# A change to a kernel

A Trainium2 kernel in raw Bass. Each change is traced through the code before it is run; then its result is given, and at the end why.

## The inputs

From the reference program:

~~~python
D_MODEL = 2048
BATCH = 1
SEQ = 256
DEPTH = 2
CHUNK = 64
N_MIXERS = 2
N_ATTN_LAYERS = (DEPTH + 1) // 2
N_GLA_LAYERS = DEPTH // 2
DIFF_HEAD_DIM = 128
DIFF_HEADS = D_MODEL // (2 * DIFF_HEAD_DIM)
Q_BLOCK = 128
GLA_HEADS = 4
GLA_KEY_DIM = D_MODEL // 2
GLA_VAL_DIM = D_MODEL
GLA_DK = GLA_KEY_DIM // GLA_HEADS
GLA_DV = GLA_VAL_DIM // GLA_HEADS
GLA_GATE_RANK = 16
GLA_GATE_TAU = 16.0
D_FF = 4 * D_MODEL
DN_ALPHA = (2.0 * DEPTH) ** 0.25
DN_BETA = (8.0 * DEPTH) ** -0.25
LN_EPS = 1e-5
RMS_EPS = 1e-6
kernel_name = "hybrid_diffattn_gla_deepnorm_encoder"
_drawn_inputs = setup_inputs
def setup_inputs(seed: int = 0) -> dict:
    key = jax.random.key(seed)
    ks = jax.random.split(key, 20)
    D = D_MODEL
    NA, NG = N_ATTN_LAYERS, N_GLA_LAYERS
    def nrm(k, shape, scale):
        return jax.random.normal(k, shape, jnp.float32) * scale
    x = nrm(ks[0], (BATCH, SEQ, D), 1.0)
    qk_cols = 4 * DIFF_HEADS * DIFF_HEAD_DIM
    v_cols = 2 * DIFF_HEADS * DIFF_HEAD_DIM
    attn_w_qkv = jnp.concatenate(
        [nrm(ks[1], (NA, D, qk_cols), D ** -0.5),
         nrm(ks[2], (NA, D, v_cols), D ** -0.5 * DN_BETA)], axis=-1)
    attn_w_o = nrm(ks[3], (NA, v_cols, D), v_cols ** -0.5 * DN_BETA)
    attn_lambda = nrm(ks[4], (NA, 4, DIFF_HEAD_DIM), 0.1)
    attn_subln = 1.0 + nrm(ks[5], (NA, 2 * DIFF_HEAD_DIM), 0.01)
    gla_w_in = jnp.concatenate(
        [nrm(ks[6], (NG, D, 2 * GLA_KEY_DIM), D ** -0.5),
         nrm(ks[7], (NG, D, GLA_VAL_DIM), D ** -0.5 * DN_BETA),
         nrm(ks[8], (NG, D, GLA_VAL_DIM), D ** -0.5),
         nrm(ks[9], (NG, D, GLA_GATE_RANK), D ** -0.5)], axis=-1)
    gla_w_gk2 = nrm(ks[10], (NG, GLA_GATE_RANK, GLA_KEY_DIM), GLA_GATE_RANK ** -0.5)
    gla_b_gk = nrm(ks[11], (NG, GLA_KEY_DIM), 0.01)
    gla_norm = 1.0 + nrm(ks[12], (NG, GLA_DV), 0.01)
    gla_w_o = nrm(ks[13], (NG, GLA_VAL_DIM, D), GLA_VAL_DIM ** -0.5 * DN_BETA)
    mlp_w1 = nrm(ks[14], (DEPTH, D, D_FF), D ** -0.5 * DN_BETA)
    mlp_w2 = nrm(ks[15], (DEPTH, D_FF, D), D_FF ** -0.5 * DN_BETA)
    ln_g = 1.0 + nrm(ks[16], (DEPTH, 2, D), 0.01)
    ln_b = nrm(ks[17], (DEPTH, 2, D), 0.01)
    return {"x": x,
            "attn_w_qkv": attn_w_qkv, "attn_w_o": attn_w_o,
            "attn_lambda": attn_lambda, "attn_subln": attn_subln,
            "gla_w_in": gla_w_in, "gla_w_gk2": gla_w_gk2, "gla_b_gk": gla_b_gk,
            "gla_norm": gla_norm, "gla_w_o": gla_w_o,
            "mlp_w1": mlp_w1, "mlp_w2": mlp_w2,
            "ln_g": ln_g, "ln_b": ln_b}
def setup_inputs(seed=0):
    import zlib
    import numpy as np
    out = dict(_drawn_inputs(seed))
    spreads = {}
    factors = {'attn_subln': 8.0, 'gla_b_gk': 8.0, 'gla_norm': 8.0, 'ln_g': 2.692, 'ln_b': 2.732}
    for name, (base, spread) in spreads.items():
        noise = np.random.default_rng([zlib.crc32(name.encode()), seed]).standard_normal(out[name].shape)
        drawn = base * np.exp(spread * noise) if base else spread * noise
        out[name] = __import__('jax').numpy.asarray(drawn.astype(out[name].dtype))
    for name, factor in factors.items():
        out[name] = (out[name] * factor).astype(out[name].dtype)
    return out
~~~

## The kernel

This version passes the check below. Parts that the changes do not touch are left out, as marked.

~~~python
import math
from contextlib import ExitStack
import concourse.bass as bass
from concourse import mybir
F32 = mybir.dt.float32
F32R = mybir.dt.float32r
ALU = mybir.AluOpType
ACT = mybir.ActivationFunctionType
AX_X = mybir.AxisListType.X
P = 128
D = 2048
SEQ = 256
TB = SEQ // P
KT = D // P
COLS = 512
TILES = 4
KPT = KT // TILES
QUARTERS = D // COLS
DEPTH = 2
FF = 4 * D
CHUNKS = FF // D
CHUNK = 64
N_CHUNKS = SEQ // CHUNK
HEADS = 8
DH = 128
PAIRS = HEADS // 2
LAM_INIT = 0.8 - 0.6 * math.exp(-0.3 * 0)
Q_SCALE = DH ** -0.5
MASKED = -3.0e38
GLA_HEADS = 4
KEY = D // 2
DK = KEY // GLA_HEADS
DKT = DK // P
DV = D // GLA_HEADS
RANK = 16
TAU = 16.0
GLA_Q_SCALE = DK ** -0.5
ALPHA = (2.0 * DEPTH) ** 0.25
LN_EPS = 1e-5
RMS_EPS = 1e-6
G_WO = 3 * PAIRS
G_MLP = [G_WO + QUARTERS, 0]
G_GLA = G_MLP[0] + 8 * CHUNKS
G_VR = G_GLA + 4
G_GWO = G_VR + 2 * GLA_HEADS
G_MLP[1] = G_GWO + QUARTERS
N_GROUPS = G_MLP[1] + 8 * CHUNKS
COLS_MLP = [2 * PAIRS, 2 * PAIRS + 4 * CHUNKS + 4]
COLS_GLA = 2 * PAIRS + 4 * CHUNKS
RES_MLP = [QUARTERS, 2 * QUARTERS + 4 * CHUNKS]
RES_GWO = QUARTERS + 4 * CHUNKS
ROWS_WO = PAIRS
ROWS_MLP = [ROWS_WO + QUARTERS, 0]
ROWS_VR = ROWS_MLP[0] + 4 * CHUNKS
ROWS_GWO = ROWS_VR + 2 * GLA_HEADS
ROWS_MLP[1] = ROWS_GWO + QUARTERS
LN_BANKS = (5, 6, 7)
def build(nc, x, attn_w_qkv, attn_w_o, attn_lambda, attn_subln, gla_w_in, gla_w_gk2, gla_b_gk,
          gla_norm, gla_w_o, mlp_w1, mlp_w2, ln_g, ln_b, out):
    ctx = ExitStack()
    with ctx:
        def sb(name, shape, dt=F32):
            return ctx.enter_context(nc.sbuf_tensor(name, shape, dt))
        def sem(name):
            return ctx.enter_context(nc.semaphore(name))
        raw = sb("raw", [P, TILES, KPT, COLS])
        hi = sb("hi", [P, TILES, KPT, COLS], F32R)
        lo = sb("lo", [P, TILES, KPT, COLS], F32R)
        X = sb("X", [P, KT, 2, SEQ], F32R)
# ... lines 70 to 73 left out
        F = nc.alloc_sbuf_tensor_at("F", [P, KT, 2, SEQ], F32R, offset=f_at)
        G = nc.alloc_sbuf_tensor_at("G", [P, GLA_HEADS, DKT, 4, SEQ], F32, offset=f_at)
        G_QD, G_KI, G_D, G_R = range(4)
# ... lines 77 to 95 left out
        def part(at, *dims):
            n = math.prod(dims)
            v = work[:, at:at + n]
            if len(dims) == 1:
                return v
            names = "abc"[:len(dims)]
            return v.rearrange(f"p ({' '.join(names)}) -> p {' '.join(names)}",
                               **{k: d for k, d in zip(names, dims)})
# ... lines 104 to 135 left out
        ps = ctx.enter_context(nc.psum_tensor("ps", [P, 8, COLS], F32))
# ... lines 137 to 145 left out
        lo_ready = sem("lo_ready")
        w_used = sem("w_used")
# ... lines 148 to 157 left out
        x_lo = sem("x_lo")
# ... lines 159 to 215 left out
        w_go = gla_w_o[0].rearrange("(t p) n -> p t n", p=P)
        w_1 = [mlp_w1[m].rearrange("(t p) n -> p t n", p=P) for m in range(DEPTH)]
        w_2 = [mlp_w2[m].rearrange("(t p) n -> p t n", p=P) for m in range(DEPTH)]
        x_rows = x[0].rearrange("(t p) n -> p t n", p=P)
        out_rows = out[0].rearrange("(t p) n -> p t n", p=P)
        def blk(t):
            return slice(t * P, (t + 1) * P)
        def place(L, i):
            return (i % TB, i // TB) if L == 0 else (i // QUARTERS, i % QUARTERS)
        def x_needed(L, j):
            return 2 * j + 2 if L == 0 else 8 * L + QUARTERS + j + 1
        block = ctx.enter_context(nc.Block())
        @block.sync
        def _(sp):
            def load_group(g, w, col, row=0):
                for j in range(TILES):
                    sp.wait_ge(lo_ready, 4 * g + j - 3)
                    sp.dma_start(raw[:, j], w[:, bass.ds(row + KPT * j, KPT), bass.ds(col, COLS)]
                                 ).then_inc(raw_full[j], 16)
            for q in range(QUARTERS):
                c = slice(q * COLS, (q + 1) * COLS)
                for t in range(TB):
                    sp.dma_start(res[:, t, c], x_rows[:, t, c]).then_inc(x_loaded[q], 16)
                sp.dma_start(raw[:, q], w_qkv[:, KPT * q:KPT * (q + 1), 0:COLS]).then_inc(raw_full[q], 16)
            load_group(1, w_qkv, D)
            with sp.Fori(0, PAIRS - 1) as c:
                load_group(3 * c + 2, w_qkv, 2 * D + COLS * c)
                load_group(3 * c + 3, w_qkv, COLS * c + COLS)
                load_group(3 * c + 4, w_qkv, COLS * c + (D + COLS))
            load_group(3 * PAIRS - 1, w_qkv, 2 * D + COLS * (PAIRS - 1))
            with sp.Fori(0, QUARTERS) as q:
                load_group(q + G_WO, w_o, COLS * q)
            def load_mlp(m):
                with sp.Fori(0, CHUNKS) as ch:
                    with sp.Fori(0, QUARTERS) as q:
                        load_group(8 * ch + q + G_MLP[m], w_1[m], D * ch + COLS * q)
                    with sp.Fori(0, QUARTERS) as q:
                        load_group(8 * ch + q + (G_MLP[m] + 4), w_2[m], COLS * q, KT * ch)
            load_mlp(0)
            with sp.Fori(0, 4) as q:
                load_group(q + G_GLA, w_in, COLS * q)
            with sp.Fori(0, GLA_HEADS) as h:
                load_group(2 * h + G_VR, w_in, COLS * h + 2 * KEY)
                load_group(2 * h + (G_VR + 1), w_in, COLS * h + (2 * KEY + D))
            with sp.Fori(0, QUARTERS) as q:
                load_group(q + G_GWO, w_go, COLS * q)
            load_mlp(1)
            for i in range(TB * QUARTERS):
                t, q = place(4, i)
                c = slice(q * COLS, (q + 1) * COLS)
                sp.wait_ge(ln_quarter, 8 * 3 + i + 1)
                sp.dma_start(out_rows[:, t, c], res[:, t, c]).then_inc(out_stored, 16)
            sp.wait_ge(out_stored, 16 * TB * QUARTERS)
        @block.gpsimd
        def _(pool):
            def load_gb(layer, i):
                for n, src in enumerate((ln_g, ln_b)):
                    pool.dma_start(ln_gb[:, n, :], src[layer, i].partition_broadcast(P)).then_inc(gb_loaded, 16)
            def scale_residual(L):
                for i in range(TB * QUARTERS):
                    t, q = place(L, i)
                    pool.wait_ge(ln_turned, 8 * L + i + 1)
                    r = res[:, t, q * COLS:(q + 1) * COLS]
                    pool.tensor_scalar(r, r, ALPHA, None, ALU.mult).then_inc(res_scaled, 1)
            def ln_powers(L):
                for t in range(TB):
                    pool.wait_ge(ln_var, 2 * (L - 1) + t + 1)
                    pool.tensor_tensor(ln_rstd[:, t, 1:2], ln_rstd[:, t, 0:1], minus_half[:, 0:1],
                                       ALU.pow).then_inc(ln_pow, 1)
            def rms_power(n, hp):
                pool.wait_ge(ms_ready, n + 1)
                pool.tensor_tensor(rms_rstd[:, hp, 1, :], rms_rstd[:, hp, 0, :], minus_half[:, :],
                                   ALU.pow).then_inc(rms_pow, 1)
            def gla_power(h):
                pool.wait_ge(gms_ready, h + 1)
                pool.tensor_tensor(rms_rstd[:, 0, 1, :], rms_rstd[:, 0, 0, :], minus_half[:, :],
                                   ALU.pow).then_inc(grms_pow, 1)
# ... lines 293 to 324 left out
            def stage_keys(h):
                if not isinstance(h, int) or h:
                    pool.wait_ge(pairs_done, h)
                pool.tensor_copy(part(0, 2048), G[:, bass.ds(h, 1)].rearrange("p h a b c -> p (h a b c)")
                                 ).then_inc(keys_staged, 1)
            def mask_pairs(h):
                pool.wait_ge(pairs_copied, h + 1)
                pool.sem_inc(pairs_seen, 1)
                d = pairT.rearrange("p (b t) -> p b t", t=P)[:, 0::2, :]
                pool.affine_select(out=d, in_=d, compare_op=ALU.is_ge, fill=0.0, base=0,
                                   pattern=[[0, 2], [1, P]], channel_multiplier=-1).then_inc(pairs_masked, 1)
            def gain_r(h):
                for t in range(TB):
                    pool.wait_ge(r_gated, 2 * h + t + 1)
                    pool.tensor_tensor(silu_r[:, t, :], silu_r[:, t, :], gla_gain, ALU.mult).then_inc(r_gained, 1)
# ... lines 340 to 359 left out
        def _(pe):
            def mm(o, w, m, start, stop):
                return pe.matmul(o, w, m, start=start, stop=stop)
            def rows_pass(g, t, acts, after=None, ready=None):
                acc = ps[:, 4 * t, :]
                for j in range(TILES):
                    if t == 0:
                        pe.wait_ge(lo_ready, 4 * g + j + 1)
                        if ready:
                            pe.wait_ge(*ready(j))
                    for k in range(KPT):
                        a = 4 * j + k
                        first, last = a == 0, a == KT - 1
                        mm(acc, acts[:, a, 0, blk(t)], hi[:, j, k, :], first, False)
                        mm(acc, acts[:, a, 0, blk(t)], lo[:, j, k, :], False, False)
                        m = mm(acc, acts[:, a, 1, blk(t)], hi[:, j, k, :], False, last)
                    if t == 1:
                        m.then_inc(w_used, 1)
                    elif j == TILES - 1:
                        m.then_inc(first_block_done, 1)
                    if after and (t, j) in after:
                        after[t, j]()
            def rows_late(g, acts, ready, bank_free, after=None):
                for t, tiles in ((0, (0, 1, 2)), (1, (0, 1, 2)), (0, (3,)), (1, (3,))):
                    for j in tiles:
                        if j == 0:
                            pe.wait_ge(*bank_free[t])
                        if t == 0:
                            pe.wait_ge(lo_ready, 4 * g + j + 1)
                            pe.wait_ge(*ready(j))
                        acc = ps[:, 4 * t, :]
                        for k in range(KPT):
# ... lines 392 to 395 left out
                        if t == 1:
                            m.then_inc(w_used, 1)
                        elif j == TILES - 1:
                            m.then_inc(first_block_done, 1)
                        if after and (t, j) in after:
                            after[t, j]()
            def cols_group(g, par, acts, after=None, ready=None):
                for j in range(TILES):
                    pe.wait_ge(lo_ready, 4 * g + j + 1)
                    if ready:
                        pe.wait_ge(*ready(j))
                    for k in range(KPT):
                        a = 4 * j + k
                        first, last = a == 0, a == KT - 1
                        for i in range(4):
                            acc = ps[:, 4 * par + i, :]
                            if first:
                                mm(acc, hi[:, j, k, blk(i)], acts[:, a, :, :], True, False)
                            m = mm(acc[:, 0:SEQ], lo[:, j, k, blk(i)], acts[:, a, 0, :], False, False)
                            if not first:
                                m = mm(acc, hi[:, j, k, blk(i)], acts[:, a, :, :], False, last)
                        if k == KPT - 1:
                            m.then_inc(w_used, 1)
                        if after and (j, k) in after:
                            after[j, k]()
            def turn_quarter(L, i):
                t, q = place(L, i)
                if L:
                    pe.wait_ge(ln_quarter, 8 * (L - 1) + i + 1)
                elif t == 0:
                    pe.wait_ge(x_loaded[q], 16 * TB)
                if i >= len(LN_BANKS):
                    pe.wait_ge(x_lo, 8 * L + i + 1 - len(LN_BANKS))
                for b in range(QUARTERS):
                    m = pe.transpose(ps[:, LN_BANKS[i % 3], blk(b)], res[:, t, blk(4 * q + b)], ident[:, :])
                m.then_inc(ln_turned, 1)
            def late_quarters(L):
                return {(0, 1): lambda: turn_quarter(L, 5), (1, 0): lambda: turn_quarter(L, 6),
                        (1, 2): lambda: turn_quarter(L, 7)}
            pe.wait_ge(consts_ready, 4)
            for i in range(4):
                turn_quarter(0, i)
            def scores(n, hp, c):
                pe.wait_ge(halves_added, 4 * c + 4)
                if hp:
                    pe.wait_ge(maxes, 4 * n)
                for s in range(2):
                    i = 2 * hp + s
                    mm(ps[:, 1 + s, 0:P], qT[:, i, blk(0)], kT[:, i, blk(0)], True, True)
                    m = mm(ps[:, 1 + s, P:P + SEQ], qT[:, i, blk(1)], kT[:, i, :], True, True)
                m.then_inc(scores_done, 1)
            def turn_mixed(n, hp):
                pe.wait_ge(mixed_ready, n + 1)
                for b in range(3):
                    m = pe.transpose(ps[:, 3 + 4 * hp, blk(b)], mixed[:, blk(b)], ident[:, :])
                m.then_inc(mixed_turned, 1)
            def weigh_values(n, hp, c):
                pe.wait_ge(mixedT_ready, n + 1)
                pe.wait_ge(v_copied, 2 * c + 2)
                o, col = ps[:, 5 + hp, :], slice(hp * SEQ, (hp + 1) * SEQ)
                mm(o[:, 0:SEQ], mixedT[:, hp, blk(0)], v_rows[:, 0, col], True, True)
                mm(o[:, SEQ:], mixedT[:, hp, blk(1)], v_rows[:, 0, col], True, False)
                mm(o[:, SEQ:], mixedT[:, hp, blk(2)], v_rows[:, 1, col], False, True).then_inc(pv_done, 1)
            def turn_output(n, hp):
                pe.wait_ge(o_normed, 2 * n + 2)
                if hp == 0:
                    pe.wait_ge(mixedT_ready, n + 2)
                bank = ps[:, 7 - 2 * hp, :]
                for e in range(2):
                    for t in range(TB):
                        m = pe.transpose(bank[:, e * SEQ + t * P:e * SEQ + (t + 1) * P],
                                         o_norm[:, hp, t, blk(e)], ident[:, :])
                m.then_inc(o_turned, 1)
            def v_group(g, c):
                pe.wait_ge(halves_added, 4 * c + 2)
                rows_pass(g, 0, X, {(0, 1): lambda: scores(2 * c, 0, c)})
                pe.wait_ge(halves_added, 4 * c + 4)
                rows_pass(g, 1, X, {(1, 0): lambda: scores(2 * c + 1, 1, c), (1, 1): lambda: turn_mixed(2 * c, 0)})
            cols_group(0, 0, X, {(0, 1): lambda: turn_quarter(0, 4), (0, 2): lambda: turn_quarter(0, 5),
                                 (1, 0): lambda: turn_quarter(0, 6), (1, 1): lambda: turn_quarter(0, 7)},
                       ready=lambda j: (x_lo, x_needed(0, j)))
            pe.wait_ge(x_lo, 8)
            cols_group(1, 1, X)
            with pe.Fori(0, PAIRS - 1) as c:
                v_group(3 * c + 2, c)
                pe.wait_ge(v_copied, 2 * c + 1)
                pe.wait_ge(maxes, 8 * c + 8)
                pe.wait_ge(mixedT_ready, 2 * c + 1)
                cols_group(3 * c + 3, 0, X, {
                    (0, 3): lambda: (weigh_values(2 * c, 0, c), turn_mixed(2 * c + 1, 1)),
# ... lines 486 to 492 left out
            rows_late(G_WO, F, lambda j: (o_lo, 2 * j + 2), ((v_copied, 2 * c + 1), (v_copied, 2 * c + 2)), {
                (0, 0): lambda: (weigh_values(2 * c, 0, c), turn_mixed(2 * c + 1, 1)),
                (0, 2): lambda: weigh_values(2 * c + 1, 1, c),
                (1, 0): lambda: turn_output(2 * c, 0), (1, 1): lambda: turn_output(2 * c + 1, 1)})
            def out_groups(g0, r0, n, acts):
                with pe.Fori(0, n) as q:
                    pe.wait_ge(res_added, 2 * q + (2 * r0 - 1))
                    rows_pass(q + g0, 0, acts)
                    pe.wait_ge(res_added, 2 * q + 2 * r0)
                    rows_pass(q + g0, 1, acts)
            def last_out_group(g, r, acts, L):
                pe.wait_ge(res_added, 2 * r - 1)
                rows_pass(g, 0, acts)
                pe.wait_ge(res_added, 2 * r)
                if L == 4:
                    rows_pass(g, 1, acts)
                    return
                rows_pass(g, 1, acts, {(1, 1): lambda: (turn_quarter(L, 0), turn_quarter(L, 1)),
                                       (1, 2): lambda: turn_quarter(L, 2), (1, 3): lambda: turn_quarter(L, 3)})
                turn_quarter(L, 4)
            out_groups(G_WO + 1, 1, QUARTERS - 2, F)
            last_out_group(G_WO + 3, 3, F, 1)
            def up_pair(m, L, g, n, r, first):
                pe.wait_ge(res_added, 2 * r - 1)
                pe.wait_ge(halves_added, 2 * n - 2)
                if first:
                    cols_group(g, 0, X, late_quarters(L), lambda j: (x_lo, x_needed(L, j)))
                    pe.wait_ge(x_lo, 8 * L + 8)
                else:
                    cols_group(g, 0, X)
                pe.wait_ge(res_added, 2 * r)
                pe.wait_ge(halves_added, 2 * n)
                cols_group(g + 1, 1, X)
            def down_first(m, ch, g, n, r):
                rows_late(g, F, lambda j: (f_lo, 8 * ch + (32 * m + 2 * j + 2)),
                          ((halves_added, 2 * n - 2), (halves_added, 2 * n)))
            def mlp(m, L):
                g0, n0, r0 = G_MLP[m], COLS_MLP[m], RES_MLP[m]
                up_pair(m, L, g0, n0, r0, True)
                up_pair(m, L, g0 + 2, n0 + 2, r0, False)
                down_first(m, 0, g0 + 4, n0 + 4, r0)
                out_groups(g0 + 5, r0 + 1, 3, F)
                with pe.Fori(1, CHUNKS - 1) as ch:
                    with pe.Fori(0, 2) as p:
                        up_pair(m, L, 8 * ch + 2 * p + g0, 4 * ch + 2 * p + n0, 4 * ch + r0, False)
                    down_first(m, ch, 8 * ch + (g0 + 4), 4 * ch + (n0 + 4), 4 * ch + r0)
                    with pe.Fori(0, 3) as q:
                        pe.wait_ge(res_added, 8 * ch + 2 * q + (2 * r0 + 1))
                        rows_pass(8 * ch + q + (g0 + 5), 0, F)
                        pe.wait_ge(res_added, 8 * ch + 2 * q + (2 * r0 + 2))
                        rows_pass(8 * ch + q + (g0 + 5), 1, F)
                ch = CHUNKS - 1
                with pe.Fori(0, 2) as p:
                    up_pair(m, L, 2 * p + (g0 + 8 * ch), 2 * p + (n0 + 4 * ch), r0 + 4 * ch, False)
                down_first(m, ch, g0 + 8 * ch + 4, n0 + 4 * ch + 4, r0 + 4 * ch)
                out_groups(g0 + 8 * ch + 5, r0 + 4 * ch + 1, 2, F)
                last_out_group(g0 + 8 * ch + 7, r0 + 4 * ch + 3, F, L + 1)
            mlp(0, 1)
            def gate_inputs():
                pe.wait_ge(x_lo, 24)
                z = ps[0:RANK, 4, :]
                for a in range(KT):
                    if a == 0:
                        mm(z, wz_hi[:, a, :], X[:, a, :, :], True, False)
                    m = mm(z[:, 0:SEQ], wz_lo[:, a, :], X[:, a, 0, :], False, False)
                    if a:
                        m = mm(z, wz_hi[:, a, :], X[:, a, :, :], False, a == KT - 1)
                m.then_inc(z_done, 1)
            def gate_scores():
                pe.wait_ge(zT_ready, 1)
                pe.wait_ge(gk2_loaded, 16)
                for i in range(KEY // P):
                    m = mm(ps[:, 4 + i // 2, (i % 2) * SEQ:(i % 2 + 1) * SEQ], w_gk2[0:RANK, blk(i)],
                           zT[0:RANK, :], True, True)
                m.then_inc(gk_done, 1)
            pe.wait_ge(res_added, 2 * RES_GWO)
            cols_group(G_GLA, 0, X, late_quarters(2) | {(2, 0): gate_inputs, (2, 3): gate_scores},
                       lambda j: (x_lo, x_needed(2, j)))
            pe.wait_ge(gk_act, 1)
            cols_group(G_GLA + 1, 1, X)
            pe.wait_ge(halves_added, 2 * COLS_GLA + 2)
            cols_group(G_GLA + 2, 0, X)
            pe.wait_ge(halves_added, 2 * COLS_GLA + 4)
            cols_group(G_GLA + 3, 1, X)
            def key_pairs(h):
                pe.wait_ge(keys_staged, h + 1)
                plan = [(0, 0, G_KI, 0), (1, 0, G_D, 0), (2, 0, G_R, 0), (2, 1, G_KI, P), (3, 0, G_R, P), (3, 1, G_D, P)]
                for chunk, sblk, kind, at in plan:
                    col = chunk * CHUNK if sblk == 0 else SEQ + (chunk - 2) * CHUNK
                    for e in range(DKT):
                        m = mm(ps[:, 1, col:col + CHUNK], keys[:, e, kind, at:at + P],
                               keys[:, e, G_QD, chunk * CHUNK:(chunk + 1) * CHUNK], e == 0, e == DKT - 1)
                m.then_inc(pairs_done, 1)
            def weigh_gla(h):
                pe.wait_ge(pairs_masked, h + 1)
                pe.wait_ge(v_copied, 2 * h + (2 * PAIRS + 2))
                mm(ps[:, 2, :], pairT[:, 0:P], gla_v[:, 0, :], True, True)
                mm(ps[:, 3, :], pairT[:, P:2 * P], gla_v[:, 0, :], True, False)
                mm(ps[:, 3, :], pairT[:, 2 * P:3 * P], gla_v[:, 1, :], False, True).then_inc(go_done, 1)
            def turn_gla(h, t):
                pe.wait_ge(go_normed, 2 * h + t + 1)
                for e in range(DV // P):
                    m = pe.transpose(ps[:, 5 + t, blk(e)], gla_o[:, t, blk(e)], ident[:, :])
                m.then_inc(go_turned, 1)
            def r_group(h):
                pe.wait_ge(v_copied, 2 * h + (2 * PAIRS + 1))
                rows_pass(2 * h + (G_VR + 1), 0, X, {(0, 0): lambda: key_pairs(h), (0, 3): lambda: weigh_gla(h)})
                pe.wait_ge(v_copied, 2 * h + (2 * PAIRS + 2))
                rows_pass(2 * h + (G_VR + 1), 1, X)
# ... lines 602 to 619 left out
        def _(act):
            def split_hi(g, j):
                act.wait_ge(raw_full[j], 16 * g + 16)
                if not isinstance(g, int) or g:
                    act.wait_ge(w_used, 4 * g + j - 3)
                act.activation(hi[:, j], raw[:, j], ACT.Copy).then_inc(hi_ready, 1)
            def split_some(g, n):
                for j in range(n):
                    split_hi(g, j)
            def split_all(g):
                split_some(g, TILES)
# ... lines 631 to 641 left out
            def x_hi_quarter(L, i):
                t, q = place(L, i)
                act.wait_ge(ln_turned, 8 * L + i + 1)
                act.activation(X[:, 4 * q:4 * q + 4, 0, blk(t)],
                               ps[:, LN_BANKS[i % 3], :].rearrange("p (b t) -> p b t", t=P),
                               ACT.Copy).then_inc(x_hi, 1)
# ... lines 648 to 655 left out
            def exps(n, hp):
                act.wait_ge(neg_max_ready, n + 1)
                for s in range(2):
                    for t, (a, b) in enumerate(((0, P), (P, 384))):
                        i = 2 * s + t
                        act.activation(probs[:, s, a:b], probs[:, s, a:b], ACT.Exp, bias=neg_max[:, i:i + 1],
                                       accum_out=row_sum[:, i:i + 1]).then_inc(exps_done, 1)
            def copy_mixedT(n, hp):
                act.wait_ge(mixed_turned, n + 1)
                act.activation(mixedT[:, hp, :], ps[:, 3 + 4 * hp, 0:384], ACT.Copy).then_inc(mixedT_ready, 1)
            def squares(n, hp):
                act.wait_ge(pv_done, n + 1)
                for t in range(TB):
                    act.activation(o_norm[:, hp, t, :], ps[:, 5 + hp, t * SEQ:(t + 1) * SEQ], ACT.Square,
                                   accum_out=sq_sum[:, hp, t:t + 1]).then_inc(sq_done, 1)
            def o_hi_head(n, hp):
                act.wait_ge(o_turned, n + 1)
                act.activation(F[:, bass.ds(2 * n, 2), 0, :],
                               ps[:, 7 - 2 * hp, :].rearrange("p (e t) -> p e t", e=2), ACT.Copy).then_inc(o_hi, 1)
            def copy_v(k, bank_done, dst):
                act.wait_ge(*bank_done)
                act.activation(dst, ps[:, 4 * k, :], ACT.Copy).then_inc(v_copied, 1)
# ... lines 678 to 714 left out
            o_hi_head(2 * c, 0)
            o_hi_head(2 * c + 1, 1)
            split_all(G_WO + 1)
            with act.Fori(0, 2) as q:
                split_all(q + (G_WO + 2))
            def ln_window(g, L):
                if L == 4:
                    return
                split_hi(g + 1, 0)
                x_hi_quarter(L, 0)
                x_hi_quarter(L, 1)
                split_hi(g + 1, 1)
                x_hi_quarter(L, 2)
                split_hi(g + 1, 2)
                x_hi_quarter(L, 3)
                split_hi(g + 1, 3)
                for i in range(QUARTERS, TB * QUARTERS):
                    x_hi_quarter(L, i)
            ln_window(G_WO + 3, 1)
            def up_window(g, n, par, k, fk):
                split_some(g + 1, 3)
                copy_halves(g, n, par, mlp_half)
                split_hi(g + 1, 3)
                for s in range(2):
                    act.wait_ge(squared, k + (s + 1))
                    act.activation(F[:, bass.ds(fk + 2 * s, 2), 0, :], mlp_hidden[:, s], ACT.Copy).then_inc(f_hi, 1)
            def mlp(m, L):
                g0, n0 = G_MLP[m], COLS_MLP[m]
                with act.Fori(0, CHUNKS - 1) as ch:
                    with act.Fori(0, 2) as p:
                        for e in range(2):
                            up_window(8 * ch + 2 * p + (g0 + e), 4 * ch + 2 * p + (n0 + e), e,
                                      8 * ch + 4 * p + (32 * m + 2 * e), 8 * p + 4 * e)
                    with act.Fori(0, 4) as q:
                        split_all(8 * ch + q + (g0 + 5))
                ch = CHUNKS - 1
                with act.Fori(0, 2) as p:
                    for e in range(2):
                        up_window(2 * p + (g0 + e + 8 * ch), 2 * p + (n0 + e + 4 * ch), e,
                                  4 * p + (32 * m + 2 * e + 8 * ch), 8 * p + 4 * e)
                with act.Fori(0, 3) as q:
                    split_all(q + (g0 + 8 * ch + 5))
                ln_window(g0 + 8 * ch + 7, L + 1)
# ... lines 758 to 770 left out
            act.wait_ge(gk_act, 2)
            act.activation(gk_tmp, gk_tmp, ACT.Exp, scale=-1.0).then_inc(gk_act, 1)
            act.wait_ge(gk_act, 3)
            act.activation(gk_tmp, gk_tmp, ACT.Ln, bias=1.0).then_inc(gk_act, 1)
            split_hi(G_GLA + 1, 3)
            act.wait_ge(scanned, 8)
            Gf = G[:, :, :, :, :].rearrange("p h e k t -> p (h e) k t")
            act.activation(Gf[:, :, G_QD, :], cum, ACT.Exp, scale=1.0 / TAU).then_inc(decays_ready, 1)
            copy_halves(G_GLA, COLS_GLA, 0, gla_half)
            act.activation(Gf[:, :, G_KI, :], cum, ACT.Exp, scale=-1.0 / TAU).then_inc(decays_ready, 1)
            act.wait_ge(to_last_ready, 1)
            act.activation(Gf[:, :, G_D, :].rearrange("p i (b c t) -> p i b c t", b=2, c=2)[:, :, :, 0, :],
                           to_last[:, :, 0::2, :], ACT.Exp, scale=1.0 / TAU).then_inc(decays_ready, 1)
            act.activation(Gf[:, :, G_R, CHUNK:P], to_last[:, :, 1, :], ACT.Exp, scale=1.0 / TAU
                           ).then_inc(decays_ready, 1)
# ... lines 786 to 792 left out
            def o_hi_gla(h, t):
                act.wait_ge(go_turned, 2 * h + t + 1)
                act.activation(F[:, bass.ds(4 * h, 4), 0, blk(t)],
                               ps[:, 5 + t, :].rearrange("p (e t) -> p e t", t=P), ACT.Copy).then_inc(go_hi, 1)
            def exp_r_block(h, t):
                act.wait_ge(*((first_block_done, 2 * h + (ROWS_VR + 2)) if t == 0
                              else (w_used, 8 * h + 4 * (G_VR + 2))))
                if t:
                    act.wait_ge(r_gated, 2 * h + t)
                act.activation(sig, ps[:, 4 * t, :], ACT.Exp, scale=-1.0).then_inc(exp_r, 1)
# ... lines 803 to 835 left out
        def _(dve):
            def split_lo(g, j):
                dve.wait_ge(hi_ready, 4 * g + j + 1)
                dve.tensor_tensor(lo[:, j], raw[:, j], hi[:, j].bitcast(F32), ALU.subtract).then_inc(lo_ready, 1)
            def split_some(g, n):
                for j in range(n):
                    split_lo(g, j)
            def split_all(g):
                split_some(g, TILES)
            def x_lo_quarter(L, i):
                t, q = place(L, i)
                dve.wait_ge(x_hi, 8 * L + i + 1)
                dve.tensor_tensor(X[:, 4 * q:4 * q + 4, 1, blk(t)],
                                  ps[:, LN_BANKS[i % 3], :].rearrange("p (b t) -> p b t", t=P),
                                  X[:, 4 * q:4 * q + 4, 0, blk(t)].bitcast(F32), ALU.subtract).then_inc(x_lo, 1)
            def add_residual(t, col, done):
                dve.wait_ge(*done)
                d = res[:, t, bass.ds(col, COLS)]
                dve.tensor_tensor(d, d, ps[:, 4 * t, :], ALU.add).then_inc(res_added, 1)
# ... lines 855 to 897 left out
            def normalise(n, hp):
                dve.wait_ge(sq_done, 2 * n + 2)
                dve.tensor_scalar(rms_rstd[:, hp, 0, :], sq_sum[:, hp, :], 1.0 / SEQ, RMS_EPS,
                                  ALU.mult, ALU.add).then_inc(ms_ready, 1)
                dve.wait_ge(rms_pow, n + 1)
                for t in range(TB):
                    dve.scalar_tensor_tensor(out=o_norm[:, hp, t, :], in0=ps[:, 5 + hp, t * SEQ:(t + 1) * SEQ],
                                             scalar=rms_rstd[:, hp, 1, t:t + 1], in1=subln,
                                             op0=ALU.mult, op1=ALU.mult).then_inc(o_normed, 1)
            def o_lo_head(n, hp):
                dve.wait_ge(o_hi, n + 1)
                dve.tensor_tensor(F[:, bass.ds(2 * n, 2), 1, :],
                                  ps[:, 7 - 2 * hp, :].rearrange("p (e t) -> p e t", e=2),
                                  F[:, bass.ds(2 * n, 2), 0, :].bitcast(F32), ALU.subtract).then_inc(o_lo, 1)
            def add_halves(n, par, dst, scale=None):
                for s in range(2):
                    dve.wait_ge(half_copied, 2 * n + (s + 1))
# ... lines 915 to 921 left out
            def v_window(g, c):
                softmax_max(2 * c, 0)
                mix_maps(2 * c, 0)
                split_lo(g + 1, 0)
                softmax_max(2 * c + 1, 1)
                split_lo(g + 1, 1)
                mix_maps(2 * c + 1, 1)
                split_lo(g + 1, 2)
                split_lo(g + 1, 3)
# ... lines 931 to 955 left out
            o_lo_head(2 * c, 0)
            o_lo_head(2 * c + 1, 1)
            def stats_of(t, q, r, static):
                dve.wait_ge(res_added, 2 * r + (t + 1))
                if static:
                    dve.bn_stats(ln_stats[:, t, q, :], res[:, t, q * COLS:(q + 1) * COLS]).then_inc(ln_dve, 1)
                else:
                    dve.bn_stats(ln_stats[:, t, bass.ds(q, 1), :].rearrange("p a b -> p (a b)"),
                                 res[:, t, bass.ds(COLS * q, COLS)]).then_inc(ln_dve, 1)
            def out_window(g, q, r, rows, with_stats, static=False):
                add_residual(0, COLS * q, (first_block_done, rows + 1))
                if with_stats:
                    stats_of(0, q, r, static)
                split_all(g + 1)
                add_residual(1, COLS * q, (w_used, 4 * g + 4))
                if with_stats:
                    stats_of(1, q, r, static)
            LN_STEPS = 2 * QUARTERS + TB * (1 + QUARTERS)
            def ln_start(L, t):
                at = ln_at(L, t)
                dve.wait_ge(ln_dve, at)
                dve.bn_aggr(ln_mean_var[:, t, :], ln_stats[:, t].rearrange("p a b -> p (a b)")).then_inc(ln_dve, 1)
                dve.wait_ge(ln_dve, at + 1)
                dve.tensor_scalar(ln_rstd[:, t, 0:1], ln_mean_var[:, t, 1:2], LN_EPS, None,
                                  ALU.add).then_inc(ln_var, 1)
                dve.wait_ge(gb_loaded, 32 * L)
            def centre(L, t, q):
                c = slice(q * COLS, (q + 1) * COLS)
                dve.scalar_tensor_tensor(out=res[:, t, c], in0=res[:, t, c], scalar=ln_mean_var[:, t, 0:1],
                                         in1=ln_gb[:, 0, c], op0=ALU.subtract, op1=ALU.mult).then_inc(ln_dve, 1)
            def scale(L, t, q):
                c = slice(q * COLS, (q + 1) * COLS)
                if q == 0:
                    dve.wait_ge(ln_pow, 2 * (L - 1) + t + 1)
                dve.wait_ge(ln_dve, ln_at(L, t) + 2 + q)
                dve.scalar_tensor_tensor(out=res[:, t, c], in0=res[:, t, c], scalar=ln_rstd[:, t, 1:2],
                                         in1=ln_gb[:, 1, c], op0=ALU.mult, op1=ALU.add).then_inc(ln_quarter, 1)
            def ln_at(L, t):
                return LN_STEPS * (L - 1) + (2 * QUARTERS - 1 + t) + t * (1 + QUARTERS)
            def ln_window(g, r, rows, L):
                q = QUARTERS - 1
                add_residual(0, COLS * q, (first_block_done, rows + 1))
                stats_of(0, q, r, True)
                ln_start(L, 0)
                for f, i in ((centre, 0), (centre, 1), (scale, 0), (centre, 2), (scale, 1), (centre, 3), (scale, 2),
                             (scale, 3)):
                    f(L, 0, i)
                if L < 4:
                    split_lo(g + 1, 0)
                    x_lo_quarter(L, 0)
                    x_lo_quarter(L, 1)
                add_residual(1, COLS * q, (w_used, 4 * g + 4))
                stats_of(1, q, r, True)
                ln_start(L, 1)
                centre(L, 1, 0)
                scale(L, 1, 0)
                if L == 4:
                    for f, i in ((centre, 1), (scale, 1), (centre, 2), (scale, 2), (centre, 3), (scale, 3)):
                        f(L, 1, i)
                    return
                for i in (2, 3, 4):
                    x_lo_quarter(L, i)
                centre(L, 1, 1)
                scale(L, 1, 1)
                split_lo(g + 1, 1)
                x_lo_quarter(L, 5)
                centre(L, 1, 2)
                scale(L, 1, 2)
                centre(L, 1, 3)
                scale(L, 1, 3)
                split_lo(g + 1, 2)
                x_lo_quarter(L, 6)
                x_lo_quarter(L, 7)
                split_lo(g + 1, 3)
            dve.wait_ge(res_scaled, 8)
            out_window(G_WO, 0, 0, ROWS_WO, True, True)
            with dve.Fori(1, QUARTERS - 1) as q:
                out_window(q + G_WO, q, q, q + ROWS_WO, True)
            ln_window(G_WO + 3, 3, ROWS_WO + 3, 1)
            def up_window(g, n, par, k, fk):
                split_some(g + 1, 3)
                dve.wait_ge(lo_ready, 4 * g + 7)
                for s in range(2):
                    dve.wait_ge(half_copied, 2 * n + (s + 1))
                    b = 4 * par + 2 * s
                    dve.tensor_tensor(mlp_hidden[:, s], ps[:, b:b + 2, 0:SEQ], mlp_half[:, s], ALU.add
                                      ).then_inc(halves_added, 1)
                for s in range(2):
                    dve.wait_ge(halves_added, 2 * n + (s + 1))
                    dve.scalar_tensor_tensor(out=mlp_hidden[:, s], in0=mlp_hidden[:, s], scalar=0.0,
                                             in1=mlp_hidden[:, s], op0=ALU.max, op1=ALU.mult).then_inc(squared, 1)
                split_lo(g + 1, 3)
                for s in range(2):
                    dve.wait_ge(f_hi, k + (s + 1))
                    dve.tensor_tensor(F[:, bass.ds(fk + 2 * s, 2), 1, :], mlp_hidden[:, s],
                                      F[:, bass.ds(fk + 2 * s, 2), 0, :].bitcast(F32), ALU.subtract
                                      ).then_inc(f_lo, 1)
            def mlp(m, L):
                g0, n0, r0, w0 = G_MLP[m], COLS_MLP[m], RES_MLP[m], ROWS_MLP[m]
                with dve.Fori(0, CHUNKS - 1) as ch:
                    with dve.Fori(0, 2) as p:
                        for e in range(2):
                            up_window(8 * ch + 2 * p + (g0 + e), 4 * ch + 2 * p + (n0 + e), e,
                                      8 * ch + 4 * p + (32 * m + 2 * e), 8 * p + 4 * e)
                    dve.wait_ge(res_scaled, 8 * (L + 1))
                    with dve.Fori(0, 4) as q:
                        out_window(8 * ch + q + (g0 + 4), q, 4 * ch + q + r0, 4 * ch + q + w0, False)
                ch = CHUNKS - 1
                with dve.Fori(0, 2) as p:
                    for e in range(2):
                        up_window(2 * p + (g0 + e + 8 * ch), 2 * p + (n0 + e + 4 * ch), e,
                                  4 * p + (32 * m + 2 * e + 8 * ch), 8 * p + 4 * e)
                with dve.Fori(0, 3) as q:
                    out_window(q + (g0 + 8 * ch + 4), q, q + (r0 + 4 * ch), q + (w0 + 4 * ch), True)
                ln_window(g0 + 8 * ch + 7, r0 + 4 * ch + 3, w0 + 4 * ch + 3, L + 1)
            mlp(0, 1)
            split_lo(G_GLA + 1, 0)
            split_lo(G_GLA + 1, 1)
            dve.wait_ge(z_half_copied, 1)
            dve.tensor_tensor(zT[0:RANK, :], ps[0:RANK, 4, 0:SEQ], z_half[0:RANK, :], ALU.add).then_inc(zT_ready, 1)
            split_lo(G_GLA + 1, 2)
            dve.wait_ge(gk_act, 4)
# ... lines 1078 to 1104 left out
            def gla_k(u):
# ... lines 1106 to 1115 left out
                for s in range(2):
# ... lines 1117 to 1132 left out
                    for e in range(DKT):
                        dve.tensor_scalar(r[:, e, 0:CHUNK], G[:, h, e, G_D, 0:CHUNK],
                                          chunk_decay[:, 2 * h + e, 0:1], None, ALU.mult).then_inc(key_step, 1)
                    dve.wait_ge(key_step, step + 6)
                    for e in range(DKT):
                        dve.tensor_scalar(r[:, e, P:2 * P], r[:, e, 0:P],
                                          chunk_decay[:, 2 * h + e, 1:2], None, ALU.mult).then_inc(key_step, 1)
            gla_q(0)
            split_some(G_GLA + 2, 3)
# ... lines 1142 to 1150 left out
            def gate_r_block(h, t):
                dve.wait_ge(exp_r, 2 * h + (t + 1))
                dve.tensor_scalar(sig, sig, 1.0, None, ALU.add).then_inc(sig_step, 1)
                dve.wait_ge(sig_step, 4 * h + (2 * t + 1))
                dve.reciprocal(sig, sig).then_inc(sig_step, 1)
                dve.wait_ge(sig_step, 4 * h + (2 * t + 2))
                dve.tensor_tensor(silu_r[:, t, :], ps[:, 4 * t, :], sig, ALU.mult).then_inc(r_gated, 1)
# ... lines 1158 to 1171 left out
            def o_lo_gla(h, t):
                dve.wait_ge(go_hi, 2 * h + (t + 1))
                dve.tensor_tensor(F[:, bass.ds(4 * h, 4), 1, blk(t)],
                                  ps[:, 5 + t, :].rearrange("p (e t) -> p e t", t=P),
                                  F[:, bass.ds(4 * h, 4), 0, blk(t)].bitcast(F32), ALU.subtract).then_inc(go_lo, 1)
            with dve.Fori(0, GLA_HEADS - 1) as h:
                r_window(h)
                o_lo_gla(h, 0)
                o_lo_gla(h, 1)
                split_all(2 * h + (G_VR + 3))
            h = GLA_HEADS - 1
            r_window(h)
            o_lo_gla(h, 0)
            o_lo_gla(h, 1)
            dve.wait_ge(res_scaled, 24)
            out_window(G_GWO, 0, RES_GWO, ROWS_GWO, True, True)
            with dve.Fori(1, QUARTERS - 1) as q:
                out_window(q + G_GWO, q, q + RES_GWO, q + ROWS_GWO, True)
            ln_window(G_GWO + 3, RES_GWO + 3, ROWS_GWO + 3, 3)
            mlp(1, 3)
_INS = ["x", "attn_w_qkv", "attn_w_o", "attn_lambda", "attn_subln", "gla_w_in", "gla_w_gk2", "gla_b_gk",
        "gla_norm", "gla_w_o", "mlp_w1", "mlp_w2", "ln_g", "ln_b"]
_OUTS = [((1, SEQ, D), "float32")]
def kernel(**inputs):
    import numpy as _np
# ... lines 1197 to 1201 left out
    for name in _INS:
        a = _np.ascontiguousarray(inputs[name])
        arrays[f"in_{name}_dram"] = a
        args.append(nc.dram_tensor(f"in_{name}_dram", a.shape, _mybir.dt.from_np(a.dtype), kind="ExternalInput").ap())
    for i, (shape, dtype) in enumerate(_OUTS):
        dt = _mybir.dt.from_np(_np.dtype(dtype))
        args.append(nc.dram_tensor(f"out_{i}_dram", shape, dt, kind="ExternalOutput").ap())
# ... lines 1209 to 1213 left out
~~~

## The check

Each version is built for the chip and then run in the instruction-level simulator with its race detector on. The run must end, and the outputs must be finite and agree with the reference within bounds. A version can fail by a data race, a semaphore race, a deadlock, NaN or inf, wrong values, a read of memory that it has not written, or a refusal by the build. The simulator fills memory that was never written with NaN and refuses most reads of bytes that still belong to an earlier tile.

## Change 1, to the kernel above

~~~diff
--- before.py
+++ after.py
@@ -222,8 +222,6 @@
             return slice(t * P, (t + 1) * P)
         def place(L, i):
             return (i % TB, i // TB) if L == 0 else (i // QUARTERS, i % QUARTERS)
-        def x_needed(L, j):
-            return 2 * j + 2 if L == 0 else 8 * L + QUARTERS + j + 1
         block = ctx.enter_context(nc.Block())
         @block.sync
         def _(sp):
@@ -429,9 +427,31 @@
                 for b in range(QUARTERS):
                     m = pe.transpose(ps[:, LN_BANKS[i % 3], blk(b)], res[:, t, blk(4 * q + b)], ident[:, :])
                 m.then_inc(ln_turned, 1)
-            def late_quarters(L):
-                return {(0, 1): lambda: turn_quarter(L, 5), (1, 0): lambda: turn_quarter(L, 6),
-                        (1, 2): lambda: turn_quarter(L, 7)}
+            def cols_by_block(g, L, after=None):
+                turn = {(1, 0): 4, (2, 0): 5, (2, 2): 6, (3, 0): 7}
+                for t in range(TB):
+                    for j in range(TILES):
+                        if t == 0:
+                            pe.wait_ge(lo_ready, 4 * g + j + 1)
+                        pe.wait_ge(x_lo, 8 * L + QUARTERS * t + j + 1)
+                        for k in range(KPT):
+                            a = 4 * j + k
+                            first, last = a == 0, a == KT - 1
+                            for i in range(4):
+                                acc = ps[:, i, :].rearrange("p (s t) -> p s t", s=2)
+                                if first:
+                                    mm(acc[:, :, blk(t)], hi[:, j, k, blk(i)], acts_of(a, t), True, False)
+                                m = mm(acc[:, 0, blk(t)], lo[:, j, k, blk(i)], X[:, a, 0, blk(t)], False, False)
+                                if not first:
+                                    m = mm(acc[:, :, blk(t)], hi[:, j, k, blk(i)], acts_of(a, t), False, last)
+                            if t == 1 and k == KPT - 1:
+                                m.then_inc(w_used, 1)
+                            if t == 0 and (j, k) in turn:
+                                turn_quarter(L, turn[j, k])
+                            if after and (t, j, k) in after:
+                                after[t, j, k]()
+            def acts_of(a, t):
+                return X[:, a, :, blk(t)]
             pe.wait_ge(consts_ready, 4)
             for i in range(4):
                 turn_quarter(0, i)
@@ -473,7 +493,7 @@
                 rows_pass(g, 1, X, {(1, 0): lambda: scores(2 * c + 1, 1, c), (1, 1): lambda: turn_mixed(2 * c, 0)})
             cols_group(0, 0, X, {(0, 1): lambda: turn_quarter(0, 4), (0, 2): lambda: turn_quarter(0, 5),
                                  (1, 0): lambda: turn_quarter(0, 6), (1, 1): lambda: turn_quarter(0, 7)},
-                       ready=lambda j: (x_lo, x_needed(0, j)))
+                       ready=lambda j: (x_lo, 2 * j + 2))
             pe.wait_ge(x_lo, 8)
             cols_group(1, 1, X)
             with pe.Fori(0, PAIRS - 1) as c:
@@ -509,14 +529,13 @@
                     return
                 rows_pass(g, 1, acts, {(1, 1): lambda: (turn_quarter(L, 0), turn_quarter(L, 1)),
                                        (1, 2): lambda: turn_quarter(L, 2), (1, 3): lambda: turn_quarter(L, 3)})
-                turn_quarter(L, 4)
             out_groups(G_WO + 1, 1, QUARTERS - 2, F)
             last_out_group(G_WO + 3, 3, F, 1)
             def up_pair(m, L, g, n, r, first):
                 pe.wait_ge(res_added, 2 * r - 1)
                 pe.wait_ge(halves_added, 2 * n - 2)
                 if first:
-                    cols_group(g, 0, X, late_quarters(L), lambda j: (x_lo, x_needed(L, j)))
+                    cols_by_block(g, L)
                     pe.wait_ge(x_lo, 8 * L + 8)
                 else:
                     cols_group(g, 0, X)
@@ -566,8 +585,7 @@
                            zT[0:RANK, :], True, True)
                 m.then_inc(gk_done, 1)
             pe.wait_ge(res_added, 2 * RES_GWO)
-            cols_group(G_GLA, 0, X, late_quarters(2) | {(2, 0): gate_inputs, (2, 3): gate_scores},
-                       lambda j: (x_lo, x_needed(2, j)))
+            cols_by_block(G_GLA, 2, {(1, 2, 3): gate_inputs, (1, 3, 1): gate_scores})
             pe.wait_ge(gk_act, 1)
             cols_group(G_GLA + 1, 1, X)
             pe.wait_ge(halves_added, 2 * COLS_GLA + 2)
@@ -721,13 +739,13 @@
                 if L == 4:
                     return
                 split_hi(g + 1, 0)
+                split_hi(g + 1, 1)
                 x_hi_quarter(L, 0)
                 x_hi_quarter(L, 1)
-                split_hi(g + 1, 1)
+                split_hi(g + 1, 2)
                 x_hi_quarter(L, 2)
-                split_hi(g + 1, 2)
+                split_hi(g + 1, 3)
                 x_hi_quarter(L, 3)
-                split_hi(g + 1, 3)
                 for i in range(QUARTERS, TB * QUARTERS):
                     x_hi_quarter(L, i)
             ln_window(G_WO + 3, 1)
@@ -962,11 +980,16 @@
                 else:
                     dve.bn_stats(ln_stats[:, t, bass.ds(q, 1), :].rearrange("p a b -> p (a b)"),
                                  res[:, t, bass.ds(COLS * q, COLS)]).then_inc(ln_dve, 1)
-            def out_window(g, q, r, rows, with_stats, static=False):
+            def out_window(g, q, r, rows, with_stats, static=False, late=False):
+                if late:
+                    split_some(g + 1, 3)
                 add_residual(0, COLS * q, (first_block_done, rows + 1))
                 if with_stats:
                     stats_of(0, q, r, static)
-                split_all(g + 1)
+                if late:
+                    split_lo(g + 1, 3)
+                else:
+                    split_all(g + 1)
                 add_residual(1, COLS * q, (w_used, 4 * g + 4))
                 if with_stats:
                     stats_of(1, q, r, static)
@@ -1004,31 +1027,33 @@
                     split_lo(g + 1, 0)
                     x_lo_quarter(L, 0)
                     x_lo_quarter(L, 1)
+                    split_lo(g + 1, 1)
                 add_residual(1, COLS * q, (w_used, 4 * g + 4))
                 stats_of(1, q, r, True)
                 ln_start(L, 1)
+                if L == 4:
+                    for i in range(QUARTERS):
+                        centre(L, 1, i)
+                        scale(L, 1, i)
+                    return
+                x_lo_quarter(L, 2)
+                split_lo(g + 1, 2)
+                x_lo_quarter(L, 3)
                 centre(L, 1, 0)
                 scale(L, 1, 0)
-                if L == 4:
-                    for f, i in ((centre, 1), (scale, 1), (centre, 2), (scale, 2), (centre, 3), (scale, 3)):
-                        f(L, 1, i)
-                    return
-                for i in (2, 3, 4):
-                    x_lo_quarter(L, i)
+                split_lo(g + 1, 3)
                 centre(L, 1, 1)
                 scale(L, 1, 1)
-                split_lo(g + 1, 1)
-                x_lo_quarter(L, 5)
+                x_lo_quarter(L, 4)
                 centre(L, 1, 2)
                 scale(L, 1, 2)
+                x_lo_quarter(L, 5)
                 centre(L, 1, 3)
                 scale(L, 1, 3)
-                split_lo(g + 1, 2)
                 x_lo_quarter(L, 6)
                 x_lo_quarter(L, 7)
-                split_lo(g + 1, 3)
             dve.wait_ge(res_scaled, 8)
-            out_window(G_WO, 0, 0, ROWS_WO, True, True)
+            out_window(G_WO, 0, 0, ROWS_WO, True, True, True)
             with dve.Fori(1, QUARTERS - 1) as q:
                 out_window(q + G_WO, q, q, q + ROWS_WO, True)
             ln_window(G_WO + 3, 3, ROWS_WO + 3, 1)
@@ -1058,14 +1083,16 @@
                             up_window(8 * ch + 2 * p + (g0 + e), 4 * ch + 2 * p + (n0 + e), e,
                                       8 * ch + 4 * p + (32 * m + 2 * e), 8 * p + 4 * e)
                     dve.wait_ge(res_scaled, 8 * (L + 1))
-                    with dve.Fori(0, 4) as q:
+                    out_window(8 * ch + (g0 + 4), 0, 4 * ch + r0, 4 * ch + w0, False, True, True)
+                    with dve.Fori(1, QUARTERS) as q:
                         out_window(8 * ch + q + (g0 + 4), q, 4 * ch + q + r0, 4 * ch + q + w0, False)
                 ch = CHUNKS - 1
                 with dve.Fori(0, 2) as p:
                     for e in range(2):
                         up_window(2 * p + (g0 + e + 8 * ch), 2 * p + (n0 + e + 4 * ch), e,
                                   4 * p + (32 * m + 2 * e + 8 * ch), 8 * p + 4 * e)
-                with dve.Fori(0, 3) as q:
+                out_window(g0 + 8 * ch + 4, 0, r0 + 4 * ch, w0 + 4 * ch, True, True, True)
+                with dve.Fori(1, QUARTERS - 1) as q:
                     out_window(q + (g0 + 8 * ch + 4), q, q + (r0 + 4 * ch), q + (w0 + 4 * ch), True)
                 ln_window(g0 + 8 * ch + 7, r0 + 4 * ch + 3, w0 + 4 * ch + 3, L + 1)
             mlp(0, 1)
@@ -1184,7 +1211,7 @@
             o_lo_gla(h, 0)
             o_lo_gla(h, 1)
             dve.wait_ge(res_scaled, 24)
-            out_window(G_GWO, 0, RES_GWO, ROWS_GWO, True, True)
+            out_window(G_GWO, 0, RES_GWO, ROWS_GWO, True, True, True)
             with dve.Fori(1, QUARTERS - 1) as q:
                 out_window(q + G_GWO, q, q + RES_GWO, q + ROWS_GWO, True)
             ln_window(G_GWO + 3, RES_GWO + 3, ROWS_GWO + 3, 3)
~~~

### Trace

1. Hunks, in order.
   - `x_needed` goes, and `late_quarters` goes. Layer 0's `ready` becomes `2 * j + 2`.
   - `cols_by_block` is new on the PE. It writes PSUM banks 0 to 3 in two token blocks, reads hi, lo and X, increments `w_used`, and turns quarters 4 to 7 into banks 5 to 7. `acts_of` is new.
   - `last_out_group` loses `turn_quarter(L, 4)`.
   - `up_pair` and the first GLA group call `cols_by_block`. The gate matmuls move to t=1.
   - ACT `ln_window`: tile splits come one place earlier.
   - DVE `out_window` gains `late`.
   - DVE `ln_window`: splits, x_lo, centre and scale are reordered.
   - The DVE MLP loops peel q=0 with `late`. The GLA output window also takes `late`.

2. Names and values. Layer 0 formerly got `2 * j + 2` through `x_needed`; it is now inline, so it is unchanged. `acts_of` is defined after `cols_by_block` but before its first call, in the same scope. Lines 602 to 619 of the PE block are left out; no printed line still uses a removed name.

3. Accumulation bits. Does the second block's start destroy the first block's sums? For bank i and t=0, `mm(acc[:, :, blk(t)], hi..., True, False)` clears the bank's bits and writes columns 0:128 and 256:384. The lo product then adds into 0:128. For a=1 to 15, lo and hi add, and stop is set at a=15. At t=1, start clears the bits of the whole bank and writes 128:256 and 384:512. The Trainium skill's PSUM page says a start clears bits, not data, over the 2 KiB bank. No t=0 matmul follows, so the finished columns stay. The four banks each get their own start. The sums equal those of `cols_group`: hi·Xhi + lo·Xhi in the first half, hi·Xlo in the second.

4. Operand shapes. `X[:, a, :, blk(t)]` is [128, 2, 128] with steps 256 and 1; the output view has the same shape and steps within one bank, 256 columns in all. The stationary operand is [128, 128] F32R, as before. The lo product has 128 columns on both sides. Partitions come from dim 0. Nothing there breaks the matmul rules.

5. X readiness. For L≥1, `place` gives quarter i = (i//4, i%4). At t=0, tile j reads k-tiles 4j to 4j+3 of block 0 and waits for x_lo 8L+j+1, which is quarter j. At t=1 it waits for 8L+4+j+1, which is quarter 4+j. With L=1: 9 to 12, then 13 to 16. Does ACT writing block 1 of X collide with PE reading block 0? The bytes are disjoint, with columns 0:128 against 128:256 in each row. x_hi for block 0 of a new layer comes after groups that read F, so old X reads are over.

6. Weight reuse. `w_used` is incremented only at t=1, k=3, once per tile, so four times a group in order j=0 to 3. `split_hi(g+1, j)` waits for 4g+j+1, so hi[j] and then lo[j] stay whole for both blocks. The increment sits on the final i=3 matmul, and matmuls complete in order. copy_halves is partly left out. The total of 4g+4 after the final tile is unchanged.

7. End of a sublayer, L=1, g=15. Does moving splits before `add_residual(1)` make a cycle?
   - ACT: split 0 needs w_used 61, split 1 needs 62. The PE gives these at t=1, j=0 and j=1, the latter before turns 0 and 1.
   - ACT then takes x_hi 0 and 1, then split 2 (w_used 63, given before turn 2), x_hi 2, split 3 (64) and x_hi 3.
   - DVE finishes all scales of block 0 (ln_quarter 4), then split 0, x_lo 0, x_lo 1 and split 1: all available by w_used 62 and turn 1.
   - DVE then waits for w_used 64. The PE reaches it after turn 2, which needs ln_quarter 3, already there. Turn 3 follows that tile and needs ln_quarter 4 and x_lo 9, already done.
   - DVE: x_lo 2, split 2, x_lo 3 follow ACT's order, and need turns 2 and 3 only.

8. Next group, g=16. The PE waits for res_added 7, given by `add_residual(0)`, which frees bank 0. Tile 0 needs lo_ready 65 and x_lo 9.
   - Tile 1, k=0, then turn 4: ln_quarter 5 and x_lo 10. DVE runs centre and scale of quarter 0 before x_lo 4, so this is met.
   - DVE runs split 3 and scale 1, then x_lo 4, which needs turn 4.
   - Tile 2 needs lo_ready 67 and x_lo 11. Turn 5 needs ln_quarter 6 and x_lo 11: met before x_lo 4.
   - DVE: scale 2, then x_lo 5 needs turn 5. Turn 6 needs ln_quarter 7 and x_lo 12: both before x_lo 5.
   - Tile 3 needs x_lo 12 and lo_ready 68. Turn 7 needs ln_quarter 8 and x_lo 13: scale 3 follows x_lo 5, which turn 5 has served.
   - x_lo 6 and 7 complete, and t=1 runs. No cycle appears.

9. LN banks. Turns 4, 5, 6 and 7 use banks 6, 7, 5 and 6. Their x_lo waits 8L+2, +3, +4 and +5 name quarters 1, 2, 3 and 4, the previous occupants. Banks 0 to 3 do not meet these. `add_residual(1)` reads bank 4, which `cols_by_block` does not write. Before `cols_group(g + 1, 1, X)`, the waits x_lo 8L+8 and res_added 2r free banks 4 to 7.

10. Statistics counters. ln_at(1,1) is 13: eight stats, one aggregate and four centres. After aggregation each centre q gives 15+q, and scale q waits for 13+2+q. Centres and scales keep order 0 to 3, at L=4 too.

11. `late` windows, g=20 (a `rows_late` group). Could splits before `add_residual(0)` stall? `rows_late` runs tiles 0 to 2 of both blocks before tile 3, so w_used 81 to 83 arrive without residual additions. Splits of group 21, tiles 0 to 2, proceed, then first_block_done, then split 3 after w_used 84. Group 20's own lo tiles and f_lo were all produced before. lo_ready keeps its order. Rows of the peeled call equal the loop's at q=0. For G_WO the PE call is printed; for G_GWO it is left out, but even block-by-block order would raise w_used without the new addition.

12. MLP loop bounds. Peeled q=0 plus `Fori(1, QUARTERS)` makes four; the last chunk has 0, then 1 and 2, then `ln_window` 3. `r` and `rows` advance as before. The static zero column matches a `with_stats` call that exists.

13. Gate at G_GLA=48. gate_inputs at (1,2,3) waits for x_lo 24, all of whose turns were in t=0, and uses bank 4, freed by res_added 2·RES_GWO. It follows w_used 195. gate_scores at (1,3,1) needs zT_ready: DVE first runs splits 0 and 1 of group 49, needing w_used 193 and 194, already given. ACT lines 758 to 770 are left out, but even split 2 before the z copy would have 195. The printed split 3 comes after the Ln, so it does not hold gate_scores. Banks 5 to 7 are read out by x_lo 24. `gk_act` 1 still guards the next group.

14. Weighing. The riskiest access is t=1's start in banks that hold finished t=0 sums; the bits-not-data rule and the stop at a=15 close it. The next is the DVE and PE handshake over quarters 4 to 7, which steps 7 and 8 follow to the end. No fault was found. The residual doubt lies in left-out lines. The forecast is a pass.

Verdict before the run: it passes the check (chance of passing: 88 in 100).

### Result

The version passed the check.

## Why change 1 passed

A near version deadlocked:

~~~text
DeadlockException: Deadlock detected!
simulate(): machine quiescent with 16 timeline(s) still parked — deadlock:
  core 0 I-10007: parked on SemWait { wait: SyncWait { sync_type: semaphore, id: 114, ant_name: Some("hi_ready"), wait_mode: sem_ge_reg, wait_value: None, wait_reg: Some("DVE_tmp_10004") }, receive_overhead_ns: 7 }
  core 0 I-11524: parked on SemWait { wait: SyncWait { sync_type: semaphore, id: 115, ant_name: Some("lo_ready"), wait_mode: sem_ge_reg, wait_value: None, wait_reg: Some("SP_tmp_254") }, receive_overhead_ns: 0 }
[cut]
~~~

From that version to this one:

~~~diff
--- before.py
+++ after.py
@@ -1085,5 +1085,5 @@
                     dve.wait_ge(res_scaled, 8 * (L + 1))
                     out_window(8 * ch + (g0 + 4), 0, 4 * ch + r0, 4 * ch + w0, False, True, True)
-                    with dve.Fori(1, 3) as q:
+                    with dve.Fori(1, QUARTERS) as q:
                         out_window(8 * ch + q + (g0 + 4), q, 4 * ch + q + r0, 4 * ch + q + w0, False)
                 ch = CHUNKS - 1
@@ -1093,5 +1093,5 @@
                                   4 * p + (32 * m + 2 * e + 8 * ch), 8 * p + 4 * e)
                 out_window(g0 + 8 * ch + 4, 0, r0 + 4 * ch, w0 + 4 * ch, True, True, True)
-                with dve.Fori(1, 2) as q:
+                with dve.Fori(1, QUARTERS - 1) as q:
                     out_window(q + (g0 + 8 * ch + 4), q, q + (r0 + 4 * ch), q + (w0 + 4 * ch), True)
                 ln_window(g0 + 8 * ch + 7, r0 + 4 * ch + 3, w0 + 4 * ch + 3, L + 1)
~~~

The easiest break is the peeled first window of each MLP chunk. In the code, every `out_window` makes two residual additions and splits the four tiles of the next group, so the peel must leave the window count unchanged. `with dve.Fori(1, QUARTERS) as q:` keeps it: q=0 is peeled, then 1, 2, 3. In the last chunk `Fori(1, QUARTERS - 1)` gives 1 and 2, and `ln_window` does the fourth.

The near version ran `Fori(1, 3)`. By the code, in chunk 0 of the first MLP (groups 16 to 23) the dropped q=3 window is the one that splits group 24, so lo_ready stays at 96. ACT still makes group 24's hi tiles, so hi_ready reaches 100. The next DVE `up_window` starts on group 25 and waits for hi_ready 101; ACT needs group 25's raw tile; SP may load that only at lo_ready 97. The message names these two waits, on hi_ready by a `DVE_tmp` register and lo_ready by an `SP_tmp` register. It prints no values, so this chunk is the likely place. The last-chunk loop, `Fori(1, 2)`, lost its window too, but lies later.

The other risk is the second block's start over finished sums. The PSUM page says that it clears bits, not data.

On a chip. No chip run of this version is shown, and a pass in the simulator leaves that open.

The trace in hindsight. The forecast was right. Step 12 decided it: it counted the windows as four, though without stating what a missing one would do. Steps 7 and 8 traced the quarter handshake soundly otherwise.

Step 7, "follow ACT's order", is false: ACT runs split 2 before x_hi 2, DVE x_lo 2 before split 2. "need turns 2 and 3 only" omits w_used 63 and 64.

Step 13, "all of whose turns were in t=0", is false: turns 0 to 3 ran in the preceding `last_out_group`; 4 to 7 run in t=0.

Step 14, "the stop at a=15 close it", needs a note for the chip: the PSUM page gives last_mm no observable effect on hardware; there, issuing all t=0 matmuls first does it.

Steps 11 and 13 leaned on left-out lines; the pass settles those doubts for the simulator only.

To carry over. When the first trip of a counted loop is peeled, recount the trips against the semaphore increments and next-group tile splits that each trip supplies. One missing window can leave the loader and the splitter waiting on each other.
